# A change to a kernel

A Trainium2 kernel in raw Bass. Each change is traced through the code before it is run; then its result is given, and at the end why.

## The inputs

From the reference program:

~~~python
D_MODEL = 1024
BATCH = 1
SEQ = 256
DEPTH = 1
HEAD_DIM = 64
N_HEADS = D_MODEL // HEAD_DIM
N_FOX_HEADS = N_HEADS // 2
N_SB_HEADS = N_HEADS - N_FOX_HEADS
FOX_WIDTH = N_FOX_HEADS * HEAD_DIM
SB_WIDTH = N_SB_HEADS * HEAD_DIM
MIX_WIDTH = FOX_WIDTH + SB_WIDTH
IN_COLS = 3 * FOX_WIDTH + N_FOX_HEADS + 3 * SB_WIDTH
D_FF = ((8 * D_MODEL // 3 + 127) // 128) * 128
CONV_WIDTH = 3
BLOCK_Q = 128
EPS = 1e-6
DEPTH_2 = 2
N_MIXERS = 2
N_HEADS_2 = 8
HEAD_DIM_2 = D_MODEL // N_HEADS_2
ATTN_WIDTH = N_HEADS_2 * HEAD_DIM_2
BLOCK = 256
TOPK_BLOCKS = 3
QUERY_CHUNK = 32
D_FF_2 = int(math.ceil((8 * D_MODEL / 3) / 256) * 256)
N_ATTN_LAYERS = (DEPTH_2 + 1) // 2
N_CONV_LAYERS = DEPTH_2 // 2
_drawn_inputs = setup_inputs
def setup_inputs(seed=0):
    out = dict(first_inputs(seed))
    for name, value in second_inputs(seed + 1).items():
        if name != "x":
            out[name + "_2"] = value
    return out
def setup_inputs(seed=0):
    import zlib
    import numpy as np
    out = dict(_drawn_inputs(seed))
    spreads = {}
    factors = {'conv_b': 4.444, 'norm_mix_2': 4.657, 'norm_ffn_2': 6.76, 'q_gain_2': 8.0, 'k_gain_2': 8.0}
    for name, (base, spread) in spreads.items():
        noise = np.random.default_rng([zlib.crc32(name.encode()), seed]).standard_normal(out[name].shape)
        drawn = base * np.exp(spread * noise) if base else spread * noise
        out[name] = __import__('jax').numpy.asarray(drawn.astype(out[name].dtype))
    for name, factor in factors.items():
        out[name] = (out[name] * factor).astype(out[name].dtype)
    return out
~~~

## The kernel

This version passes the check below. Parts that the changes do not touch are left out, as marked.

~~~python
from contextlib import ExitStack
import concourse.bass as bass
from concourse import mybir
F32 = mybir.dt.float32
F32R = mybir.dt.float32r
ACT = mybir.ActivationFunctionType
ALU = mybir.AluOpType
AX = mybir.AxisListType
P = 128
T = 256
D = 1024
KT = D // P
FF = 2816
FT = FF // P
CW = 256
UNIT = 4 * CW
# ... lines 17 to 19 left out
IN1, OUT1, UP1, DOWN1 = 0, 12, 16, 38
QKV, OUT2, UP2, DOWN2 = 49, 61, 65, 87
IN3, OUT3, UP3, DOWN3, CHUNKS = 98, 110, 114, 136, 147
RAW = 4
SPLIT = 4
PAIRS = FF // CW
ADA = 24
ADA_W = 2048
V_ATTN, V_FOX, V_SB, V_FFN, V_FINAL, V_MIX2, V_FFN2 = 0, 8, 12, 16, 24, 32, 48
# ... lines 29 to 39 left out
VALUES1 = [(3, 1), (4, 0), (4, 1), (5, 0), (6, 1), (7, 0), (7, 1), (8, 0),
           (9, 0), (9, 1), (10, 0), (10, 1), (12, 0), (12, 1), (13, 0), (13, 0)]
SCORES2 = [(3, 0), (4, 0), (5, 0), (6, 0), (8, 0), (9, 0), (11, 0), (11, 1)]
PROBS2 = [(4, 0), (5, 0), (6, 0), (7, 0), (9, 0), (10, 0), (11, 1), (12, 1)]
VALUES2 = [(5, 0), (6, 0), (8, 0), (8, 1), (11, 0), (11, 1), (12, 1), (13, 1)]
# ... lines 45 to 50 stand in the diff
def at(const, step, i):
    return const if i is None else i * step + const
def heads_at(plan, c, h):
    return [head for head, slot in enumerate(plan) if slot == (c, h)]
def cols(const, step, i, size):
    return slice(const, const + size) if i is None else bass.ds(i * step + const, size)
def model_kernel(nc, x, attn_norm_g, w_in, forget_bias, fox_out_g, sb_out_g, w_out, ffn_norm_g, w_up,
# ... lines 58 to 60 left out
    with ctx:
        def sb(name, shape, dt=F32, stack=ctx):
            return stack.enter_context(nc.sbuf_tensor(name, shape, dt))
        def sem(name):
            return ctx.enter_context(nc.semaphore(name))
        w_raw = sb("w_raw", [P, RAW, 2 * UNIT])
        w_hi = sb("w_hi", [P, SPLIT, UNIT], F32R)
        w_lo = sb("w_lo", [P, SPLIT, UNIT], F32R)
        res = sb("res", [P, KT, T])
        act_hi = sb("act_hi", [P, KT, T], F32R)
        act_lo = sb("act_lo", [P, KT, T], F32R)
# ... lines 72 to 74 left out
        mod = sb("mod", [P, 2, 6 * KT])
        gain2 = sb("gain2", [P, 4, KT])
        silu_c = sb("silu_c", [P, KT])
        silu_e = sb("silu_e", [P, KT])
# ... lines 79 to 87 left out
        before = sb("before", [P, 2, P])
# ... lines 89 to 92 left out
        wf_raw = sb("wf_raw", [P, KT, 8])
        wf_hi = sb("wf_hi", [P, KT, 8], F32R)
        wf_lo = sb("wf_lo", [P, KT, 8], F32R)
# ... lines 96 to 101 left out
        phase = ExitStack()
        scr = sb("scr", [P, KT, T], stack=phase)
# ... lines 104 to 111 left out
        phase = ExitStack()
# ... lines 113 to 129 left out
        phase = ExitStack()
        hid_hi = sb("hid_hi", [P, FT, T], F32R, stack=phase)
        hid_lo = sb("hid_lo", [P, FT, T], F32R, stack=phase)
        conv = sb("conv", [P, 4, T], stack=phase)
        gated = sb("gated", [P, 2, T], stack=phase)
        hidden = sb("hidden", [P, 2, T], stack=phase)
        phase.close()
        phase = ExitStack()
        ot_hi = sb("ot_hi", [P, KT, T], F32R, stack=phase)
        ot_lo = sb("ot_lo", [P, KT, T], F32R, stack=phase)
        q2 = sb("q2", [P, KT, T], stack=phase)
        k2 = sb("k2", [P, KT, T], stack=phase)
        v2 = sb("v2", [P, 2, D], stack=phase)
        logit2 = sb("logit2", [P, 2, 3 * P], stack=phase)
        prob2 = sb("prob2", [P, 2, 3 * P], stack=phase)
        prob2_t = sb("prob2_t", [P, 2, 3 * P], stack=phase)
        h_sq = sb("h_sq", [P, 2 * T], stack=phase)
        h_a = sb("h_a", [P, 2 * T], stack=phase)
        h_y = sb("h_y", [P, 2 * T], stack=phase)
        h_t = sb("h_t", [P, 2 * T], stack=phase)
        phase.close()
        cgate, short, bprod = q2[:, 0:2, :], q2[:, 2:4, :], q2[:, 4:6, :]
        cu = q2[:, 6:8, :]
        bank = [ctx.enter_context(nc.psum_tensor(f"bank{n}", [P, 512], F32)) for n in range(8)]
        w_landed = [sem(f"w_landed{n}") for n in range(RAW)]
# ... lines 155 to 160 stand in the diff
        ada_zero = sem("ada_zero")
        ada_red = sem("ada_red")
        mod_done = sem("mod_done")
        x_landed = sem("x_landed")
        g_landed = sem("g_landed")
# ... lines 166 to 174 left out
        res_ready = sem("res_ready")
        sq_ready = sem("sq_ready")
# ... lines 177 to 222 left out
        hid_lo_r = sem("hid_lo_r")
# ... lines 224 to 249 left out
        def unit(buf, u):
            return buf[:, u % SPLIT, :]
        def raw_half(c, h):
            return w_raw[:, c % RAW, h * UNIT:(h + 1) * UNIT]
        def vcol(tile, n, step=0, i=None):
            return vec[:, tile, cols(n, step, i, 1)]
        order1 = [(kind, base + CW * g) for q, k, v in ((("fq", 0), ("fk", 512), ("fv", 1024)),
# ... lines 257 to 259 left out
        for n, c in enumerate(QK_AT):
            order2[c] = (("k", D), ("q", 0))[n % 2][0], (D, 0)[n % 2] + CW * (n // 2)
        for n, c in enumerate(V_AT):
            order2[c] = "v", 2 * D + CW * n
        order3 = [(kind, base + CW * g) for g in range(4) for kind, base in (("c", D), ("u", 2 * D), ("b", 0))]
        def rows(a, k=None):
            a = a if k is None else a[:, k, :]
            return a.rearrange("a (k p) -> (a k) p", p=P)
        vectors = [(0, V_FOX, rows(fox_out_g)), (0, V_SB, rows(sb_out_g)),
                   (0, V_FFN, rows(ffn_norm_g)), (0, V_FINAL, final_norm_g.rearrange("(k p) -> k p", p=P)),
                   (0, V_MIX2, rows(norm_mix_2)), (0, V_FFN2, rows(norm_ffn_2)), (0, V_QG, q_gain_2),
                   (0, V_KG, k_gain_2), (0, V_C, rows(c_2)), (3, 0, rows(b_ada_2)),
                   (V_CONVB[0], V_CONVB[1], rows(conv_b))]
        vectors += [(0, V_CONV2 + KT * k, rows(conv_w_2, k)) for k in range(3)]
        vectors += [(*V_TAP[k], rows(conv_w, k)) for k in range(3)]
        block = ctx.enter_context(nc.Block())
        @block.sync
        def _(sp):
            def wide(w):
                return w.rearrange("(k p) n -> p k n", p=P)
            def load(c, src, i=None):
                if c >= RAW:
                    sp.wait_ge(lo_ready, at(2 * (c - RAW) + 2, 8, i))
                dst = w_raw[:, c % RAW, :].rearrange("p (k n) -> p k n", n=src.shape[2])
                sp.dma_start(dst, src).then_inc(w_landed[c % RAW], 16)
            def load_gated(c0, w, straight):
                def pair(c, p, i):
                    for n in range(2):
                        load(c + n, w[:, :, cols(n * FF + CW * p, 2 * CW, i, CW)], i)
                for p in range(straight):
                    pair(c0 + 2 * p, p, None)
                with sp.Fori(0, (PAIRS - straight) // 2) as i:
                    for j in range(2):
                        pair(c0 + 2 * (straight + j), straight + j, i)
            def load_out(c0, w):
# ... lines 295 to 305 stand in the diff
            w = wide(w_in[0])
            for n, (_, col) in enumerate(order1):
                load(IN1 + n, w[:, :, col:col + CW])
                if n == 1:
                    for tile, row, src in vectors:
                        sp.dma_start(v_in[row:row + src.shape[0], tile, :], src).then_inc(v_landed, 16)
            load_out(OUT1, wide(w_out[0]))
            load_gated(UP1, wide(w_up[0]), 1)
            load_down(DOWN1, wide(w_down[0]))
            w = wide(w_qkv_2[0])
            for n, (_, col) in enumerate(order2):
                load(QKV + n, w[:, :, col:col + CW])
            load_out(OUT2, wide(w_o_2[0]))
            load_gated(UP2, wide(w_gate_up_2[0]), 3)
            load_down(DOWN2, wide(w_down_2[0]))
            w = wide(w_in_2[0])
            for n, (_, col) in enumerate(order3):
                load(IN3 + n, w[:, :, col:col + CW])
            load_out(OUT3, wide(w_out_2[0]))
            load_gated(UP3, wide(w_gate_up_2[1]), 1)
            load_down(DOWN3, wide(w_down_2[1]))
# ... lines 327 to 331 left out
        def _(pool):
# ... lines 333 to 351 left out
            for l in range(2):
                for s in range(3):
                    def fetch(j, i=None):
                        pool.dma_start(ada_raw[:, j, :], w_ada_2[l][cols(j * P, 2 * P, i, P), s * ADA_W:(s + 1) * ADA_W]
# ... lines 356 to 378 left out
        def _(act):
            def split(c, i=None):
                act.wait_ge(w_landed[c % RAW], at(16 * (c // RAW + 1), 16, i))
                for h in range(2):
                    split_unit(c, h, i)
            def split_unit(c, h, i=None):
                u = 2 * c + h
                if h == 0:
                    act.wait_ge(w_landed[c % RAW], at(16 * (c // RAW + 1), 16, i))
                if u >= SPLIT:
                    act.wait_ge(unit_done, at(u - SPLIT + 1, 8, i))
                act.activation(unit(w_hi, u), raw_half(c, h), ACT.Copy).then_inc(hi_ready, 1)
            def squares(n, version):
                for j in range(4):
                    act.wait_ge(res_ready, 4 * version + j + 1)
                    act.activation(scr[:, 2 * j:2 * j + 2, :], res[:, 2 * j:2 * j + 2, :],
                                   ACT.Square).then_inc(sq_ready, 1)
            def norm(n, m=None, shift=None, late=None):
                if late is not None:
                    split_unit(*late)
                act.wait_ge(na_ready, n + 1)
                act.activation(n_y[:], n_a[:], ACT.Ln, scale=-2.0).then_inc(ln_ready, 1)
                act.wait_ge(ln_ready, n + 1)
                act.activation(n_y[:], n_y[:], ACT.Exp, scale=-0.5).then_inc(y_ready, 1)
                if n in (1, 4, 6):
                    act.preload_act_table_set(SILU_SET)
                if m is None:
                    return
                for j in range(4):
                    act.wait_ge(hx_ready, 8 * m + 2 * j + 2)
                    if shift is None:
                        act.activation(act_hi[:, 2 * j:2 * j + 2, :], scr[:, 2 * j:2 * j + 2, :],
                                       ACT.Copy).then_inc(h_hi, 2)
                    else:
                        for k in (2 * j, 2 * j + 1):
                            act.activation(act_hi[:, k, :], scr[:, k, :], ACT.Identity,
                                           bias=shift(k)).then_inc(h_hi, 1)
            def gated_pair(c, pair, p, i, convolve):
                gate, val = bank[2 * (p % 2)], bank[2 * (p % 2) + 1]
                act.wait_ge(unit_done, at(2 * c + 4, 8, i))
                if convolve:
                    for q in range(4):
                        src = (gate, val)[q // 2][:, (q % 2) * T:(q % 2 + 1) * T]
                        f = (q // 2) * FT + 2 * p + q % 2
                        act.activation(conv[:, q, :], src, ACT.Identity, bias=vcol(2, 44 + f, 4, i),
                                       scale=vcol(2, f, 4, i)).then_inc(cv_lin, 1)
# ... lines 425 to 430 left out
                act.activation(hid_hi[:, cols(2 * p, 4, i, 2), :], hidden[:], ACT.Copy).then_inc(hid_hi_r, 1)
            def gated_layer(c0, pair0, straight, convolve):
                def step(c, pair, p, i):
                    split(c + 2, i)
                    split(c + 3, i)
                    gated_pair(c, pair, p, i, convolve)
                for p in range(straight):
                    step(c0 + 2 * p, pair0 + p, p, None)
                with act.Fori(0, (PAIRS - straight) // 2) as i:
                    for j in range(2):
                        p = straight + j
                        step(c0 + 2 * p, pair0 + p, p, i)
            def down_layer(c0):
                act.preload_act_table_set(LOG_EXP_SET)
                def rows(d, i=None):
# ... lines 446 to 461 stand in the diff
            squares(0, 0)
            act.wait_ge(f_landed, 32)
            act.activation(wf_hi[:], wf_raw[:], ACT.Copy).then_inc(wf_ready, 1)
            split_unit(0, 0)
            norm(0, 0, late=(0, 1))
            split(1)
            act.wait_ge(vec_ready, 4)
            act.activation(silu_e[:], vec[:, 0, V_C:V_C + KT], ACT.Exp, scale=-1.0).then_inc(silu_r, 1)
# ... lines 470 to 515 left out
            def forget_move(group):
                for n in range(4 * group, 4 * group + 4):
                    row, src = 64 * (1 - n % 2), slice(n % 2 * T, (n % 2 + 1) * T)
# ... lines 519 to 534 left out
            def output_hi(g):
                for j in (2 * g, 2 * g + 1):
                    act.wait_ge(ot_turned, j + 1)
                    for k in (2 * j, 2 * j + 1):
                        dst = fox_hi[:, k, :] if g == 0 else act_hi[:, k, :]
                        ins = act.activation(dst, bank[2 + j][:, (k % 2) * T:(k % 2 + 1) * T], ACT.Copy,
                                             scale=vcol(0, V_FOX + k))
                    ins.then_inc(ot1_hi, 1)
            for c in range(14):
                for h in range(2):
# ... lines 545 to 550 left out
                    split_unit(c + 2, h)
# ... lines 552 to 557 left out
                        output_rms(0)
                    if (c, h) == (10, 1):
                        output_hi(0)
            output_squares(1)
            output_rms(1)
# ... lines 563 to 577 stand in the diff
                if n:
                    act.wait_ge(qk_ss, n)
                act.activation(h_sq[:], src, ACT.Square)
                dst = (k2, q2)[n % 2][:, 2 * (n // 2):2 * (n // 2) + 2, :]
                act.activation(dst, src.rearrange("p (t n) -> p t n", n=T), ACT.Copy).then_inc(qk_sq, 1)
# ... lines 583 to 603 left out
            for c in range(15):
                for h in range(2):
                    split_unit(QKV + c + 2, h)
                    if h == 0 and c - 1 in QK_AT:
                        head_rms(QK_AT.index(c - 1))
# ... lines 609 to 621 stand in the diff
                if c % 3 == 1:
                    act.wait_ge(cu_ready, g + 1)
                    for t in range(2):
                        act.activation(short[:, t, :], cu[:, t, :], ACT.Identity, bias=0.0,
                                       scale=vcol(0, V_CONV2 + 2 * KT + 2 * g + t)).then_inc(sc_lin, 1)
                if c % 3 == 2:
                    act.wait_ge(sc_out, g + 1)
# ... lines 629 to 637 stand in the diff
                act.wait_ge(out_turned, 2 * t + 1)
                act.activation(o_sb[:, t, 0:512], bank[2 * t][:, :], ACT.Copy).then_inc(out_ready[t], 1)
        @block.vector
        def _(dve):
            seq = [0]
# ... lines 643 to 646 left out
            def split_unit(c, h, i=None):
                u = 2 * c + h
                dve.wait_ge(hi_ready, at(u + 1, 8, i))
                dve.tensor_tensor(unit(w_lo, u), raw_half(c, h), unit(w_hi, u).bitcast(F32),
                                  ALU.subtract).then_inc(lo_ready, 1)
            def split(c, i=None):
                for h in range(2):
                    split_unit(c, h, i)
            def ada(n, i=None):
                s, k = n % ADA // 8, n % 8
                if n % 8 == 0 or i is not None:
# ... lines 658 to 661 left out
                dve.scalar_tensor_tensor(ada_acc[:, s, :], ada_raw[:, n % 2, :], silu_c[:, cols(k, ada_step[0], i, 1)],
                                         ada_acc[:, s, :], ALU.mult, ALU.add).then_inc(ada_used, 1)
            ada_step = [4]
            def norm(n, gain, shift=None, version=None, late=None):
                dve.wait_ge(ss_ready, n + 1)
                dve.tensor_scalar(n_a[:], bank[SUM_BANK[n]][:, 0:T], -0.5 / D, -0.5 * EPS, ALU.mult,
                                  ALU.add).then_inc(na_ready, 1)
                if late is not None:
                    split_unit(*late)
                dve.wait_ge(y_ready, n + 1)
                link(dve.tensor_tensor(n_t[:], n_y[:], n_y[:], ALU.mult))
                link(dve.tensor_tensor(n_t[:], n_t[:], n_a[:], ALU.mult))
                link(dve.scalar_tensor_tensor(rstd[:], n_t[:], 1.5, n_y[:], ALU.add, ALU.mult))
                def part(k):
                    dst = scr if version is None else res
                    ins = dve.scalar_tensor_tensor(dst[:, k, :], res[:, k, :], gain(k), rstd[:], ALU.mult, ALU.mult)
                    if version is None:
                        ins.then_inc(hx_ready, 1)
                    elif k % 2:
                        ins.then_inc(res_ready, 1)
                def rest(j):
                    dve.wait_ge(h_hi, 8 * hn[0] + 2 * j + 2)
                    pair = slice(2 * j, 2 * j + 2)
                    if shift is None:
                        dve.tensor_tensor(act_lo[:, pair, :], scr[:, pair, :], act_hi[:, pair, :].bitcast(F32),
                                          ALU.subtract).then_inc(h_lo, 1)
                    else:
                        for k in (2 * j, 2 * j + 1):
                            ins = dve.scalar_tensor_tensor(act_lo[:, k, :], scr[:, k, :], shift(k),
                                                           act_hi[:, k, :].bitcast(F32), ALU.add, ALU.subtract)
                        ins.then_inc(h_lo, 1)
                for j in range(4):
                    part(2 * j)
                    part(2 * j + 1)
                    if version is None and j:
                        rest(j - 1)
                if version is None:
                    rest(3)
                    hn[0] += 1
# ... lines 701 to 711 stand in the diff
                if gate is None:
                    link(dve.tensor_tensor(res[:, pair, :], src[:].rearrange("p (t n) -> p t n", n=T), res[:, pair, :],
                                           ALU.add))
                else:
                    for t in range(2):
# ... lines 717 to 721 left out
            def gated_pair(c, pair, p, i, convolve):
                gate, val = bank[2 * (p % 2)], bank[2 * (p % 2) + 1]
                if convolve:
                    for half, (src, done) in enumerate(((gate, gate_conv), (val, val_conv))):
                        dve.wait_ge(cv_lin, at(4 * pair + 2 * half + 2, 8, i))
                        for tap in (1, 0):
                            lag = 2 - tap
                            for q in (2 * half, 2 * half + 1):
# ... lines 730 to 733 left out
                                ins = dve.scalar_tensor_tensor(conv[:, q, lag:T], src[:, (q % 2) * T:(q % 2 + 1) * T - lag],
                                                               vcol(tile, base + f, 4, i), conv[:, q, lag:T],
# ... lines 736 to 744 left out
                if pair or i is not None:
                    dve.wait_ge(hid_lo_r, at(pair, 2, i))
                dve.tensor_tensor(hidden[:], value, gated[:], ALU.mult).then_inc(prod_ready, 1)
                dve.wait_ge(hid_hi_r, at(pair + 1, 2, i))
                kt = cols(2 * p, 4, i, 2)
                dve.tensor_tensor(hid_lo[:, kt, :], hidden[:], hid_hi[:, kt, :].bitcast(F32),
                                  ALU.subtract).then_inc(hid_lo_r, 1)
            def gated_layer(c0, pair0, straight, convolve, ada0=None):
                def step(c, pair, p, i, j=None):
                    split(c + 2, i)
                    split(c + 3, i)
                    if ada0 is not None and i is not None:
                        ada(ada0 + j, i)
                    gated_pair(c, pair, p, i, convolve)
                for p in range(straight):
                    step(c0 + 2 * p, pair0 + p, p, None)
                ada_step[0] = 2
                with dve.Fori(0, (PAIRS - straight) // 2) as i:
                    for j in range(2):
                        p = straight + j
                        step(c0 + 2 * p, pair0 + p, p, i, j)
                ada_step[0] = 4
            def down_layer(c0, ada0, gate):
                def rows(d, i=None):
# ... lines 769 to 787 stand in the diff
                dve.wait_ge(ada_red, piece + 1)
                link(dve.tensor_tensor(mod[:, l, first:last + 1], bank[7][:, first:last + 1],
                                       vec[:, 3, 6 * KT * l + first:6 * KT * l + last + 1], ALU.add))
                dve.sem_inc(mod_done, 1)
                for n, (sc, g) in enumerate(((SC_M, V_MIX2), (SC_F, V_FFN2))):
                    if first <= sc <= last:
                        link(dve.scalar_tensor_tensor(gain2[:, 2 * l + n, :], mod[:, l, sc:sc + KT], 1.0,
                                                      vec[:, 0, g + KT * l:g + KT * (l + 1)], ALU.add, ALU.mult))
# ... lines 796 to 800 left out
            dve.tensor_copy(vec[:, 0, 0:KT], bank[4][:, 0:KT]).then_inc(g_ready, 1)
            dve.wait_ge(wf_ready, 1)
            dve.tensor_tensor(wf_lo[:], wf_raw[:], wf_hi[:].bitcast(F32), ALU.subtract).then_inc(wf_ready, 1)
            split_unit(0, 0)
            dve.wait_ge(res_ready, 4)
            dve.wait_ge(g_ready, 1)
            norm(0, lambda k: vcol(0, V_ATTN + k), late=(0, 1))
            split(1)
            for n in range(4):
                first = KT if n == 0 else 0
# ... lines 811 to 818 left out
            link(dve.tensor_tensor(silu_c[:], vec[:, 0, V_C:V_C + KT], silu_e[:], ALU.mult))
            def place(c):
# ... lines 821 to 823 left out
                dve.wait_ge(unit_done, 2 * c + 2)
                if kind[1] == "v":
                    base = CW * (c // 3)
                    dve.tensor_copy(v_tok[:, :, base:base + CW], src).then_inc(proj_free, 1)
                elif kind == "sq":
                    dve.tensor_scalar(q_sb[:, 2 * g:2 * g + 2, :], src, 0.125, None, ALU.mult).then_inc(proj_free, 1)
                else:
# ... lines 831 to 833 left out
                    for half in range(2):
                        rows = slice(64 * half, 64 * half + 64)
                        ins = dve.tensor_scalar(pad[rows, 4 * g + half:4 * g + 4:2, :], src[rows], scale, None, ALU.mult)
# ... lines 837 to 900 left out
            def output_lo(g):
                for j in (2 * g, 2 * g + 1):
                    dve.wait_ge(ot1_hi, j + 1)
                    for k in (2 * j, 2 * j + 1):
                        hi, lo = (fox_hi, fox_lo) if g == 0 else (act_hi, act_lo)
                        ins = dve.scalar_tensor_tensor(lo[:, k, :], bank[2 + j][:, (k % 2) * T:(k % 2 + 1) * T],
                                                       vcol(0, V_FOX + k), hi[:, k, :].bitcast(F32), ALU.mult, ALU.subtract)
                    ins.then_inc(ot1_lo, 1)
            EARLY = ((1, 1), (11, 1))
            for c in range(14):
                for h in range(2):
# ... lines 912 to 927 left out
                    split_unit(c + 2, h)
# ... lines 929 to 938 left out
                    if (c, h) in ADA_AT1:
                        ada(ADA_AT1.index((c, h)))
            output_mean(1)
            output_norm(1)
            output_lo(1)
# ... lines 944 to 956 stand in the diff
                a, src = (h_a[:], bank[7][:]) if n % 2 == 0 else (q_rms[:, 0, :], bank[7][:, 0:4])
                dve.tensor_scalar(a, src, -0.5 / P, -0.5 * EPS, ALU.mult, ALU.add).then_inc(qk_a, 1)
            def head_norm(n):
                dve.wait_ge(qk_y, n + 1)
                a, y, t = (h_a[:], h_y[:], h_t[:]) if n % 2 == 0 else (q_rms[:, 0, :], q_rms[:, 1, :], q_rms[:, 2, :])
# ... lines 962 to 966 left out
                else:
                    link(dve.scalar_tensor_tensor(t, t, 1.5, y, ALU.add, ALU.mult))
                    dst = k2[:, 2 * (n // 2):2 * (n // 2) + 2, :]
                    dve.scalar_tensor_tensor(dst, dst, qk_gain[:], t.rearrange("p (t n) -> p t n", n=T),
# ... lines 971 to 993 left out
            for c in range(14):
                for h in range(2):
                    split_unit(QKV + c + 2, h)
                    if h == 0 and c - 1 in QK_AT:
                        head_mean(QK_AT.index(c - 1))
                    if h == 1 and c in V_AT:
                        n = V_AT.index(c)
                        dve.wait_ge(unit_done, 2 * (QKV + c) + 2)
                        dve.tensor_copy(v2[:, :, CW * n:CW * (n + 1)], bank[c % 2][:].rearrange("p (t n) -> p t n", n=T)
                                        ).then_inc(v2_ready, 1)
                    attend2(c, h)
                    if h == 1 and c - 1 in QK_AT:
                        head_norm(QK_AT.index(c - 1))
                    if (c, h) in ADA_AT2:
                        ada(ADA + ADA_AT2.index((c, h)))
# ... lines 1009 to 1019 stand in the diff
                g = c // 3
                src = bank[c % 2][:].rearrange("p (t n) -> p t n", n=T)
                dve.wait_ge(unit_done, 2 * (IN3 + c) + 2)
                if c % 3 == 0:
                    link(dve.tensor_copy(cgate, src))
                    dve.sem_inc(proj_free, 1)
                elif c % 3 == 1:
# ... lines 1027 to 1029 left out
                    for tap in (1, 0):
                        lag = 2 - tap
                        for t in range(2):
# ... lines 1033 to 1036 left out
                            dve.scalar_tensor_tensor(short[:, t, lag:T], cu[:, t, 0:T - lag],
                                                     vcol(0, V_CONV2 + KT * tap + 2 * g + t), short[:, t, lag:T],
                                                     ALU.mult, ALU.add).then_inc(sc_tap, 1)
                else:
# ... lines 1041 to 1044 left out
                    dve.wait_ge(sc_hi, g + 1)
                    pair = slice(2 * g, 2 * g + 2)
                    dve.tensor_tensor(ot_lo[:, pair, :], bprod, ot_hi[:, pair, :].bitcast(F32),
                                      ALU.subtract).then_inc(sc_lo, 1)
            split(OUT3 + 2)
# ... lines 1050 to 1056 stand in the diff
            for t in range(2):
                dve.wait_ge(out_turned, 2 * t + 2)
                dve.tensor_copy(o_sb[:, t, 512:D], bank[2 * t + 1][:, :]).then_inc(out_ready[t], 1)
        @block.tensor
        def _(pe):
            def products(dst, a_hi, a_lo, b_hi, b_lo, start, stop):
                pe.matmul(dst, a_hi, b_hi, start=start, stop=False, skip_group_check=True)
                pe.matmul(dst, a_hi, b_lo, start=False, stop=False, skip_group_check=True)
                return pe.matmul(dst, a_lo, b_hi, start=False, stop=stop, skip_group_check=True)
            def half_chunk(c, h, dst, src_hi, src_lo, i=None, ready=None, moving=False):
                u = 2 * c + h
                pe.wait_ge(lo_ready, at(u + 1, 8, i))
                whi, wlo = unit(w_hi, u), unit(w_lo, u)
                for k in range(4 * h, 4 * h + 4):
                    if ready is not None:
                        ready(k)
                    for t in range(2):
                        o = dst[:, t * T:(t + 1) * T]
                        first, last = k == 0 and t == 0, k == KT - 1
                        if moving:
                            w = slice((k % 4) * CW, (k % 4 + 1) * CW)
                            tok = slice(t * P, (t + 1) * P)
                            ins = products(o, src_hi[:, k, tok], src_lo[:, k, tok], whi[:, w], wlo[:, w], first, last)
                        else:
                            w = slice((k % 4) * CW + t * P, (k % 4) * CW + (t + 1) * P)
                            ins = products(o, whi[:, w], wlo[:, w], src_hi[:, k, :], src_lo[:, k, :], first, last)
                ins.then_inc(unit_done, 1)
            def chunk(c, dst, src_hi, src_lo, i=None, ready=None):
                for h in range(2):
# ... lines 1086 to 1101 stand in the diff
            def square_sums(n):
                for j in range(4):
                    pe.wait_ge(sq_ready, 4 * n + j + 1)
                    for k in (2 * j, 2 * j + 1):
                        ins = pe.matmul(bank[SUM_BANK[n]][:, 0:T], ones[:], scr[:, k, :], start=k == 0, stop=k == KT - 1)
                ins.then_inc(ss_ready, 1)
            def gated_layer(c0, pair0, straight, norm_no):
                def step(c, pair, p, i, ready=None):
                    if pair > 1 or i is not None:
                        pe.wait_ge(prod_ready, at(pair - 1, 2, i))
                    chunk(c, bank[2 * (p % 2)], act_hi, act_lo, i, ready)
                    chunk(c + 1, bank[2 * (p % 2) + 1], act_hi, act_lo, i)
                for p in range(straight):
                    step(c0 + 2 * p, pair0 + p, p, None, operand(norm_no) if p == 0 else None)
                with pe.Fori(0, (PAIRS - straight) // 2) as i:
                    for j in range(2):
                        p = straight + j
                        step(c0 + 2 * p, pair0 + p, p, i)
            def down_layer(c0, pair0):
                def rows(d, i=None):
                    pe.wait_ge(hid_lo_r, at(pair0 + d + 1, 4, i))
                    for h in range(2):
                        u = 2 * (c0 + d) + h
                        pe.wait_ge(lo_ready, at(u + 1, 8, i))
                        kt = 2 * d + h
                        for o in range(KT):
                            w = slice(o * P, (o + 1) * P)
                            ins = products(bank[4 + o // 2][:, (o % 2) * T:(o % 2 + 1) * T], unit(w_hi, u)[:, w],
# ... lines 1130 to 1140 stand in the diff
                if piece:
                    pe.wait_ge(mod_done, piece)
                for m in range(first, last + 1):
                    ins = pe.matmul(bank[7][:, m:m + 1], ada_acc[:, m // 16, m % 16 * P:(m % 16 + 1) * P], ones[:, 0:1],
# ... lines 1145 to 1154 left out
            pe.transpose(bank[4][:, 0:KT], v_in[0:KT, 0, :], ident[0:KT, 0:KT]).then_inc(g_turned, 1)
# ... lines 1156 to 1161 left out
            def forget_rows():
                pe.wait_ge(wf_ready, 2)
                for k in range(KT):
                    pe.wait_ge(h_lo, k // 2 + 1)
                    ins = products(bank[2][0:8, 0:T], wf_hi[:, k, :], wf_lo[:, k, :], act_hi[:, k, :], act_lo[:, k, :],
                                   k == 0, k == KT - 1)
# ... lines 1168 to 1223 left out
            def weighted_values(h):
# ... lines 1225 to 1227 left out
                d = slice(64 * (h % 8), 64 * (h % 8) + 64)
# ... lines 1229 to 1262 left out
            def out1_chunk(n, h):
# ... lines 1264 to 1267 left out
                output_chunk(OUT1, n, h, lambda k: (fox_hi if k < 4 else act_hi)[:, k, :],
                             lambda k: (fox_lo if k < 4 else act_lo)[:, k, :],
                             lambda k: pe.wait_ge(ot1_lo, k // 2 + 1))
            for c in range(14):
                if 2 <= c < 12:
                    pe.wait_ge(proj_free, c - 1)
                for h in range(2):
                    if c < 12:
                        half_chunk(c, h, bank[c % 2], act_hi, act_lo, ready=operand(0) if c == 0 else None,
# ... lines 1277 to 1294 left out
            gated_layer(UP1, 0, 1, 1)
            down_layer(DOWN1, 0)
# ... lines 1297 to 1312 left out
            def attend2(c, half):
                for s in heads_at(SCORES2, c, half):
# ... lines 1315 to 1318 left out
                    pe.matmul(b[:, 0:P], q2[:, s, 0:P], k2[:, s, 0:P], start=True, stop=True)
                    pe.matmul(b[:, P:3 * P], q2[:, s, P:T], k2[:, s, :], start=True, stop=True).then_inc(s2_done, 1)
# ... lines 1321 to 1339 left out
            def out2_chunk(n, h):
# ... lines 1341 to 1344 left out
                output_chunk(OUT2, n, h, lambda k: ot_hi[:, k, :], lambda k: ot_lo[:, k, :],
                             lambda k: pe.wait_ge(o2_lo, k + 1))
            for c in range(16):
# ... lines 1348 to 1352 left out
                for h in range(2):
                    if c < 12:
                        half_chunk(QKV + c, h, bank[c % 2], act_hi, act_lo, ready=operand(2) if c == 0 else None,
# ... lines 1356 to 1363 left out
            gated_layer(UP2, PAIRS, 3, 3)
            down_layer(DOWN2, PAIRS)
            square_sums(5)
            mod_sums(4)
            for c in range(12):
                if c >= 2:
                    pe.wait_ge(proj_free, 12 + c - 1)
                chunk(IN3 + c, bank[c % 2], act_hi, act_lo, ready=operand(4) if c == 0 else None)
            pe.wait_ge(proj_free, 24)
            for n in range(4):
                for h in range(2):
                    output_chunk(OUT3, n, h, lambda k: ot_hi[:, k, :], lambda k: ot_lo[:, k, :],
# ... lines 1376 to 1379 left out
            gated_layer(UP3, 2 * PAIRS, 1, 5)
            down_layer(DOWN3, 2 * PAIRS)
# ... lines 1382 to 1405 left out
~~~

## The check

Each version is built for the chip and then run in the instruction-level simulator with its race detector on. The run must end, and the outputs must be finite and agree with the reference within bounds. A version can fail by a data race, a semaphore race, a deadlock, NaN or inf, wrong values, a read of memory that it has not written, or a refusal by the build. The simulator fills memory that was never written with NaN and refuses most reads of bytes that still belong to an earlier tile.

## Change 1, to the kernel above

~~~diff
--- before.py
+++ after.py
@@ -45,6 +45,7 @@
 ADA_AT1 = [(1, 0), (1, 1), (2, 1), (3, 1), (4, 0), (4, 1), (5, 1), (6, 1), (7, 0), (7, 1), (10, 0), (10, 1),
            (11, 1), (12, 0), (12, 1)]
 ADA_AT2 = [(0, 0), (2, 0), (5, 0), (7, 0), (8, 0), (10, 0), (12, 0), (13, 0)]
+BANKS_DONE = {OUT1: 0, DOWN1: 1, OUT2: 4, DOWN2: 5, OUT3: 8, DOWN3: 9}
 QK_AT, V_AT = (0, 1, 2, 3, 5, 6, 8, 9), (4, 7, 10, 11)
 SH_M, SC_M, G_M, SH_F, SC_F, G_F = (KT * n for n in range(6))
 PIECES = ((0, 0, 15), (0, 16, 31), (0, 32, 47), (1, 0, 15), (1, 16, 31), (1, 32, 39), (1, 40, 47))
@@ -155,6 +156,7 @@
         hi_ready = sem("hi_ready")
         lo_ready = sem("lo_ready")
         unit_done = sem("unit_done")
+        bank_done = sem("bank_done")
         proj_free = sem("proj_free")
         ada_landed = [sem(f"ada_landed{n}") for n in range(2)]
         ada_used = sem("ada_used")
@@ -295,11 +297,12 @@
                 for n in range(4):
                     load(c0 + n, w[:, 4 * (n // 2):4 * (n // 2) + 4, n % 2 * 2 * CW:(n % 2 + 1) * 2 * CW])
             def load_down(c0, w):
-                for d in range(3):
+                for d in range(2):
                     load(c0 + d, w[:, 2 * d:2 * d + 2, :])
                 with sp.Fori(0, 2) as i:
                     for j in range(4):
-                        load(c0 + 3 + j, w[:, cols(6 + 2 * j, 8, i, 2), :], i)
+                        load(c0 + 2 + j, w[:, cols(4 + 2 * j, 8, i, 2), :], i)
+                load(c0 + 10, w[:, 20:22, :])
             for t in range(2):
                 sp.dma_start(x_in[:, t, :], x[0, t * P:(t + 1) * P, :]).then_inc(x_landed, 16)
             sp.dma_start(v_in[0:KT, 0, :], rows(attn_norm_g)).then_inc(g_landed, 16)
@@ -446,16 +449,17 @@
                     if d:
                         split_unit(c0 + d + 1, 1, i)
                     split_unit(c0 + d + 2, 0, i)
-                for d in range(3):
-                    rows(d)
+                rows(0)
+                rows(1)
                 if c0 == DOWN3:
-                    for d in range(3, 9):
+                    for d in range(2, 9):
                         rows(d)
                     split_unit(c0 + 10, 1)
                     return
                 with act.Fori(0, 2) as i:
                     for j in range(4):
-                        rows(3 + j, i)
+                        rows(2 + j, i)
+                split_unit(c0 + 11, 1)
             act.preload_act_table_set(LOG_EXP_SET)
             act.dma_start(wf_raw[:], w_in[0].rearrange("(k p) n -> p k n", p=P)[:, :, 1536:1544]).then_inc(f_landed, 16)
             act.dma_start(fbias[:], forget_bias.rearrange("a n -> n a")).then_inc(f_landed, 16)
@@ -563,15 +567,16 @@
             act.wait_ge(unit_done, 2 * OUT1)
             output_hi(1)
             split(OUT1 + 4)
-            split_unit(OUT1 + 5, 0)
             squares(1, 1)
-            norm(1, 1, late=(UP1 + 1, 1))
+            norm(1, 1, late=(UP1 + 1, 0))
+            split_unit(UP1 + 1, 1)
             gated_layer(UP1, 0, 1, True)
             down_layer(DOWN1)
             squares(2, 2)
-            norm(2, late=(QKV + 1, 1))
+            norm(2, late=(QKV + 1, 0))
             squares(3, 3)
             norm(3, 2, shift=lambda k: mod[:, 0, SH_M + k:SH_M + k + 1])
+            split_unit(QKV + 1, 1)
             def head_squares(n):
                 act.wait_ge(unit_done, 2 * (QKV + QK_AT[n]) + 2)
                 src = bank[QK_AT[n] % 2][:, :]
@@ -609,13 +614,14 @@
                     if h == 1 and c in QK_AT:
                         head_squares(QK_AT.index(c))
                     attend2(c, h)
-            split_unit(UP2 + 1, 0)
             squares(4, 4)
-            norm(4, 3, shift=lambda k: mod[:, 0, SH_F + k:SH_F + k + 1], late=(UP2 + 1, 1))
+            norm(4, 3, shift=lambda k: mod[:, 0, SH_F + k:SH_F + k + 1], late=(UP2 + 1, 0))
+            split_unit(UP2 + 1, 1)
             gated_layer(UP2, PAIRS, 3, False)
             down_layer(DOWN2)
             squares(5, 5)
-            norm(5, 4, shift=lambda k: mod[:, 1, SH_M + k:SH_M + k + 1], late=(IN3 + 1, 1))
+            norm(5, 4, shift=lambda k: mod[:, 1, SH_M + k:SH_M + k + 1], late=(IN3 + 1, 0))
+            split_unit(IN3 + 1, 1)
             for c in range(12):
                 split(IN3 + c + 2)
                 g = c // 3
@@ -629,9 +635,9 @@
                     act.activation(ot_hi[:, 2 * g:2 * g + 2, :], bprod, ACT.Copy).then_inc(sc_hi, 1)
             for n in range(3):
                 split(OUT3 + n + 2)
-            split_unit(OUT3 + 5, 0)
             squares(6, 6)
-            norm(6, 5, shift=lambda k: mod[:, 1, SH_F + k:SH_F + k + 1], late=(UP3 + 1, 1))
+            norm(6, 5, shift=lambda k: mod[:, 1, SH_F + k:SH_F + k + 1], late=(UP3 + 1, 0))
+            split_unit(UP3 + 1, 1)
             gated_layer(UP3, 2 * PAIRS, 1, False)
             down_layer(DOWN3)
             for t in range(2):
@@ -701,11 +707,13 @@
             hn = [0]
             def add_up(c0, gate=None):
                 for n in (2, 3):
-                    split_unit(c0 + n + 2, 0)
                     if n == 2:
-                        split_unit(c0 + n + 2, 1)
-                    dve.wait_ge(unit_done, 2 * (c0 + n) + 2)
+                        split(c0 + 4)
                     for j in (2 * n - 4, 2 * n - 3):
+                        if j == 2:
+                            dve.wait_ge(bank_done, BANKS_DONE[c0] + 1)
+                        else:
+                            dve.wait_ge(unit_done, 2 * (c0 + n) + 2)
                         update(bank[j], j, gate)
             def update(src, j, gate):
                 pair = slice(2 * j, 2 * j + 2)
@@ -769,19 +777,23 @@
                     if d:
                         split_unit(c0 + d + 1, 1, i)
                     split_unit(c0 + d + 2, 0, i)
-                for d in range(3):
-                    rows(d)
+                rows(0)
+                rows(1)
                 if c0 == DOWN3:
-                    for d in range(3, 9):
+                    for d in range(2, 9):
                         rows(d)
                     split_unit(c0 + 10, 1)
                 else:
                     with dve.Fori(0, 2) as i:
                         for j in range(4):
                             ada(ada0 + j, i)
-                            rows(3 + j, i)
-                dve.wait_ge(unit_done, 2 * (c0 + 11))
+                            rows(2 + j, i)
+                    split_unit(c0 + 11, 1)
                 for j in range(4):
+                    if j < 3:
+                        dve.wait_ge(bank_done, BANKS_DONE[c0] + j + 1)
+                    else:
+                        dve.wait_ge(unit_done, 2 * (c0 + 11))
                     update(bank[4 + j], j, gate)
             def modulation(piece):
                 l, first, last = PIECES[piece]
@@ -944,13 +956,15 @@
             for n in range(len(ADA_AT1), 16):
                 ada(n)
             add_up(OUT1)
-            norm(1, lambda k: vcol(0, V_FFN + k), late=(UP1 + 1, 1))
+            norm(1, lambda k: vcol(0, V_FFN + k), late=(UP1 + 1, 0))
+            split_unit(UP1 + 1, 1)
             modulation(0)
             gated_layer(UP1, 0, 1, True)
             down_layer(DOWN1, 16, None)
-            norm(2, lambda k: vcol(0, V_FINAL + k), version=3, late=(QKV + 1, 1))
+            norm(2, lambda k: vcol(0, V_FINAL + k), version=3, late=(QKV + 1, 0))
             modulation(1)
             norm(3, lambda k: gain2[:, 0, k:k + 1], shift=lambda k: mod[:, 0, SH_M + k:SH_M + k + 1])
+            split_unit(QKV + 1, 1)
             modulation(2)
             def head_mean(n):
                 dve.wait_ge(qk_ss, n + 1)
@@ -1009,11 +1023,13 @@
                     for s in heads_at(SCORES2, c, h):
                         weights2(s)
             add_up(OUT2, lambda k: mod[:, 0, G_M + k:G_M + k + 1])
-            norm(4, lambda k: gain2[:, 1, k:k + 1], shift=lambda k: mod[:, 0, SH_F + k:SH_F + k + 1], late=(UP2 + 1, 1))
+            norm(4, lambda k: gain2[:, 1, k:k + 1], shift=lambda k: mod[:, 0, SH_F + k:SH_F + k + 1], late=(UP2 + 1, 0))
+            split_unit(UP2 + 1, 1)
             modulation(3)
             gated_layer(UP2, PAIRS, 3, False, ADA + 8)
             down_layer(DOWN2, ADA + 16, lambda k: mod[:, 0, G_F + k:G_F + k + 1])
-            norm(5, lambda k: gain2[:, 2, k:k + 1], shift=lambda k: mod[:, 1, SH_M + k:SH_M + k + 1], late=(IN3 + 1, 1))
+            norm(5, lambda k: gain2[:, 2, k:k + 1], shift=lambda k: mod[:, 1, SH_M + k:SH_M + k + 1], late=(IN3 + 1, 0))
+            split_unit(IN3 + 1, 1)
             modulation(4)
             for c in range(12):
                 split(IN3 + c + 2)
@@ -1050,7 +1066,8 @@
             split(OUT3 + 3)
             add_up(OUT3, lambda k: mod[:, 1, G_M + k:G_M + k + 1])
             modulation(5)
-            norm(6, lambda k: gain2[:, 3, k:k + 1], shift=lambda k: mod[:, 1, SH_F + k:SH_F + k + 1], late=(UP3 + 1, 1))
+            norm(6, lambda k: gain2[:, 3, k:k + 1], shift=lambda k: mod[:, 1, SH_F + k:SH_F + k + 1], late=(UP3 + 1, 0))
+            split_unit(UP3 + 1, 1)
             modulation(6)
             gated_layer(UP3, 2 * PAIRS, 1, False)
             down_layer(DOWN3, None, lambda k: mod[:, 1, G_F + k:G_F + k + 1])
@@ -1086,16 +1103,25 @@
                     half_chunk(c, h, dst, src_hi, src_lo, i, ready)
             def output_chunk(c0, n, h, k_hi, k_lo, ready=None):
                 u = 2 * (c0 + n) + h
+                if n == 3 and h == 0:
+                    return
                 pe.wait_ge(lo_ready, u + 1)
-                for r in range(2):
-                    k = 4 * (n // 2) + 2 * h + r
-                    if ready is not None:
-                        ready(k)
-                    for o in range(4):
-                        w = slice(r * 2 * CW + o * P, r * 2 * CW + (o + 1) * P)
-                        dst = bank[2 * (n % 2) + o // 2][:, (o % 2) * T:(o % 2 + 1) * T]
-                        ins = products(dst, unit(w_hi, u)[:, w], unit(w_lo, u)[:, w], k_hi(k), k_lo(k),
-                                       k == 0 and o % 2 == 0, k == KT - 1)
+                tiles = range(2) if n < 3 else range(-2, 2)
+                for outputs in (range(4),) if n < 3 else (range(2), range(2, 4)):
+                    for r in tiles:
+                        k = 4 * (n // 2) + 2 * h + r
+                        if ready is not None and outputs[0] == 0:
+                            ready(k)
+                        w_unit = u if r >= 0 else u - 1
+                        for o in outputs:
+                            w = slice(r % 2 * 2 * CW + o * P, r % 2 * 2 * CW + (o + 1) * P)
+                            dst = bank[2 * (n % 2) + o // 2][:, (o % 2) * T:(o % 2 + 1) * T]
+                            ins = products(dst, unit(w_hi, w_unit)[:, w], unit(w_lo, w_unit)[:, w], k_hi(k), k_lo(k),
+                                           k == 0 and o % 2 == 0, k == KT - 1)
+                        if n == 3 and outputs[0] == 2 and r == -1:
+                            ins.then_inc(unit_done, 1)
+                    if n == 3 and outputs[0] == 0:
+                        ins.then_inc(bank_done, 1)
                 ins.then_inc(unit_done, 1)
             def operand(n):
                 return lambda k: pe.wait_ge(h_lo, 4 * n + k // 2 + 1) if k % 2 == 0 else None
@@ -1130,11 +1156,24 @@
                                            unit(w_lo, u)[:, w], hid_hi[:, cols(kt, 8, i, 1), :], hid_lo[:, cols(kt, 8, i, 1), :],
                                            kt == 0 and o % 2 == 0, False)
                         ins.then_inc(unit_done, 1)
-                for d in range(3):
-                    rows(d)
+                rows(0)
+                rows(1)
                 with pe.Fori(0, 2) as i:
                     for j in range(4):
-                        rows(3 + j, i)
+                        rows(2 + j, i)
+                pe.wait_ge(hid_lo_r, pair0 + 11)
+                pe.wait_ge(lo_ready, 2 * (c0 + 11))
+                for j in range(4):
+                    for h in range(2):
+                        u, kt = 2 * (c0 + 10) + h, 20 + h
+                        for o in (2 * j, 2 * j + 1):
+                            w = slice(o * P, (o + 1) * P)
+                            ins = products(bank[4 + j][:, (o % 2) * T:(o % 2 + 1) * T], unit(w_hi, u)[:, w],
+                                           unit(w_lo, u)[:, w], hid_hi[:, kt, :], hid_lo[:, kt, :], False, h == 1)
+                        if j == 3:
+                            ins.then_inc(unit_done, 1)
+                    if j < 3:
+                        ins.then_inc(bank_done, 1)
             def mod_sums(piece):
                 l, first, last = PIECES[piece]
                 pe.wait_ge(ada_used, ADA * l + 8 * (last // 16 + 1))
~~~

### Trace

1. The hunks in diff order.
   - `BANKS_DONE`: base counts per layer, for a new semaphore `bank_done`.
   - SP `load_down`: straight chunks 0 and 1, loop chunks 2..9, last chunk 10.
   - ACT `down_layer`: rows 0 and 1 straight, loop 2..9, then `split_unit(c0 + 11, 1)`.
   - ACT sequence: each `late` becomes half 0, with half 1 after the norm. The `split_unit(.., 0)` ahead of `squares` is removed before UP1, UP2 and UP3.
   - DVE `add_up`: `split(c0 + 4)`. Update j=2 waits on `bank_done`, j=3 on `unit_done`.
   - DVE `down_layer`: the same row split, with updates j=0..2 on `bank_done`.
   - DVE sequence: the same `late` shift.
   - PE `output_chunk`: n=3 is done in one call, bank 2 first and then bank 3.
   - PE `down_layer`: row 10 is issued bank by bank over banks 4..7.

2. Do the weight loads still cover everything once? `cols(4 + 2 * j, 8, i, 2)` gives k-tiles 4..11 for i=0 and 12..19 for i=1, in chunks 2..5 and 6..9. Then `w[:, 20:22, :]` goes to chunk 10. Four chunks per trip match RAW=4 and the 16 added to each `w_landed`. Tiles 0..21 are covered once.

3. Is the unit order on ACT and DVE still consecutive? Rows(0) splits (c0+2,0). Middle row 5 splits (c0+6,1),(c0+7,0). Row 9 splits (c0+10,1),(c0+11,0). Then come (c0+11,1), late (c0+12,0) and (c0+12,1). For DOWN1, c0+11 = 49 = QKV, so late is (QKV+1,0), as written. DOWN3 stops at (c0+10,1) through row 8. Both engines agree, and `hi_ready` and `lo_ready` keep counting units.

4. Could the down layer block? PE waits for `lo_ready >= 2*(c0+11)`, met by row 9's (c0+10,1). ACT's unit 2c0+23 needs `unit_done >= 2c0+20`, exactly rows 0..9. Late unit 2c0+24 needs 2c0+21, given at j=3, h=0, the last reader of that slot. The final unit then gives 2c0+22, which is DVE's wait for j=3. No cycle appears.

5. `bank_done` counts: OUT gives one and DOWN gives three per layer. The bases 0, 1, 4, 5, 8, 9 follow, and the end is 12. Only PE increments it, in order, so each threshold has one meaning.

6. PE n=3 arithmetic. With h=1, `k = 4 + 2 + r` for r=-2..1 gives 4,5,6,7. `w_unit` is u-1,u-1,u,u, and `r % 2` is 0,1,0,1. The first pass has o=0,1 in bank 2, the second o=2,3 in bank 3. All starts are false and stop falls at k=7. `unit_done` first rises after r=-1 of the second pass, when unit u-1 has no reader left, and then at the end. Matmuls complete in program order, as the Trainium skill's tensor engine page says, so `bank_done` means bank 2 is finished. DVE reading bank 2 while PE writes bank 3 is on different banks.

7. Values for U = 2*(c0+3): units U+2 and U+3 need `unit_done` U-1 and U, available after n=2. Late U+4 needs U+1, met by the increment in pass two. U+5 needs U+2. This closes without a hang.

8. What else did the old wait in `add_up` protect? Before, j=2 waited for `unit_done >= 2*(c0+3)+2`, so every matmul of n=3 had finished, with all its operand reads. Now `bank_done` comes after pass one only, and pass two again reads `k_hi(k), k_lo(k)` for k=4..7. The update of j=2 makes res pair 2 and raises `res_ready`. ACT's `squares` then passes `4 * version + 3` and writes `scr[:, 4:6, :]`.

9. Does `scr` share bytes with those operands? It is allocated with `stack=phase` right after a fresh `ExitStack()`. `hid_hi` and later `ot_hi` also come first in their phases, each after a close where printed. The close of the scr phase lies in the omitted lines 104 to 111. Separate phase stacks serve only to reuse space, so the layout puts all three at one base. `scr` is 8*256*4 = 8192 bytes, `ot_hi` the same 8192, so scr tile k lies on `ot_hi` tile k.

10. Down layer against this overlay: row 10 reads hid tiles 20 and 21. In `hid_hi` they sit at bytes 20480..22527, and in `hid_lo` at 43008 and up. `scr` ends at 8192, over hid tiles 0..7, read in rows 0..3. PE finished those before `bank_done`. The early squares are harmless there.

11. OUT1: for k=4..7 the lambda takes `act_hi` and `act_lo`, allocated on `ctx`, not in a phase. The squares of version 1 do not touch them.

12. OUT2: the operands are `ot_hi[:, k, :]`. Pass two reads tiles 4,5,6,7 after `bank_done` = 5. Meanwhile DVE passes `BANKS_DONE[OUT2] + 1` = 5, updates res pair 2, and ACT in `squares(4, 4)` writes `scr[:, 4:6, :]`, the bytes of `ot_hi` tiles 4 and 5. Is any other wait in between? ACT's last split before it is UP2's second half, which needs only `unit_done` U. The removed `split_unit(UP2 + 1, 0)` waited for U+1, and its half now comes in `norm`, after the squares. DVE's `split(c0 + 4)` also needs only n=2. Nothing printed orders the write after pass two's reads.

13. Was the old scheme clean under the same overlay? Squares j=0,1 ran during n=3 and wrote tiles 0..3, whose last readers were n=0,1. Tiles 4..7 waited for n=3 whole. That fits the overlay exactly, and the change breaks only j=2. OUT3 repeats the pattern with version 6, later.

14. Other early accesses: `n_a`, `n_y` and `rstd` start behind `ss_ready`, which PE raises after all its work. `mod_sums` in bank 7 still precedes its DVE reader through `ada_red`.

15. Weighing: counts, slots and PSUM banks close. The forecast is a data race in OUT2, ACT's write of `scr[:, 4:6]` against PE's second-pass reads of `ot_hi[:, 4:6]`. It is unordered on every schedule and so visible to the race detector even if timing were kind. The doubt is the unseen close of the scr phase.

Verdict before the run: it fails with a data race (chance of passing: 20 in 100).

### Result

The version failed with a data race.

~~~text
RaceCondition: Single-core race (core 0)
WRITE(scr) without proper synchronization with prior op READ(ot_hi) which is PE instruction #3456, but this WRITE is only synchronized with PE instructions through #3450.
Prior Instruction I-6985 :  PE Matmult out=[dt.float32@bank3_set+256:[[512, 128], [1, 256]]] in=[dt.float32r@ot_hi_set+1024:[[2048, 128], [1, 256]], dt.float32r@w_lo_set+384:[[4096, 128], [1, 128]]] start_tensor_calc=False stop_tensor_calc=False tile_size=(128, 128) tile_position=(0, 0) 
Current Instruction I-1565 : ACT Activation wait:S[res_ready]>=19 out=[dt.float32@scr_set+1024:[[2048, 128], [1, 512]]] in=[dt.float32@res_set+1024:[[2048, 128], [1, 512]], 0, 1, 0] func=ActivationFunctionType.Square  update:S[sq_ready]++1
~~~

## Trying a fix

Step 12 found this. `res_ready` >= 19 is version 4, j=2. #3450 ends pass one, and #3456 is pass two's `w_lo` product for k=4, o=3. The write needs the `unit_done` increment after r=-1. `squares(6, 6)` has the same slip for OUT3.

~~~diff
--- before.py
+++ after.py
@@ -392,6 +392,8 @@
                     act.wait_ge(unit_done, at(u - SPLIT + 1, 8, i))
                 act.activation(unit(w_hi, u), raw_half(c, h), ACT.Copy).then_inc(hi_ready, 1)
-            def squares(n, version):
+            def squares(n, version, tiles_read=None):
                 for j in range(4):
+                    if j == 2 and tiles_read is not None:
+                        act.wait_ge(unit_done, tiles_read)
                     act.wait_ge(res_ready, 4 * version + j + 1)
                     act.activation(scr[:, 2 * j:2 * j + 2, :], res[:, 2 * j:2 * j + 2, :],
@@ -615,5 +617,5 @@
                         head_squares(QK_AT.index(c))
                     attend2(c, h)
-            squares(4, 4)
+            squares(4, 4, 2 * UP2 - 1)
             norm(4, 3, shift=lambda k: mod[:, 0, SH_F + k:SH_F + k + 1], late=(UP2 + 1, 0))
             split_unit(UP2 + 1, 1)
@@ -636,5 +638,5 @@
             for n in range(3):
                 split(OUT3 + n + 2)
-            squares(6, 6)
+            squares(6, 6, 2 * UP3 - 1)
             norm(6, 5, shift=lambda k: mod[:, 1, SH_F + k:SH_F + k + 1], late=(UP3 + 1, 0))
             split_unit(UP3 + 1, 1)
~~~

The counts are 129 and 227, each given by the first increment of pass two, after every read of tiles 4 and 5 and before any need for ACT's squares, so no cycle forms. Tiles 6 and 7 still follow the final increment through DVE's update of j=3. DVE keeps its early update after `bank_done`. The remaining risk is a fault in left-out lines or in the down layers that this race hid; the printed slot counts close. Chance of passing: 86 in 100.

The patched version passed the check.

The passing run confirms that OUT2's race is gone; the patched version was not run on a chip. The patch cures the fault: ACT's write at j=2 now follows the last reads of tiles 4 and 5. It gives up the overlap of that write with pass two's products for k=4 and 5, while DVE's early update stays. The same mend for OUT3, in `squares(6, 6, 2 * UP3 - 1)`, was not tested alone.

## Why change 1 failed

The rule comes from the code and the message: `scr` and `ot_hi` share bytes, so an ACT write to `scr` needs a semaphore path from PE's last read of those bytes. Before the change, DVE's wait for `2 * (c0 + n) + 2` ahead of residual pair 2 covered all of n = 3, and so protected these reads. A second wait was lost too: `split_unit(UP2 + 1, 0)` stood ahead of ACT's `squares(4, 4)` and waited for `unit_done` 129, which the old n = 3 gave after its h = 0 half, the last reads of tiles 4 and 5. The patch restores that count ahead of j=2.

On a chip the accesses are equally unordered. The Trainium skill's architecture page calls unsynchronized access to the same memory a real hazard. Whether data would actually be spoiled was not run.

The trace in hindsight. The forecast was right. Step 12 decided it, and step 8 had already found what the old wait protected.

Step 9 rested on left-out lines for the close of the `scr` phase; the failing run settles the overlay of `scr` on `ot_hi`. Step 14's claim about `ada_red` also rests on partly unseen lines; the patched version raised no complaint there.

Step 13 names the old protection correctly. Its repetition in OUT3, named in step 13, was not reached by the failing run. The patched version adds a wait there as well, so no run shows that race by itself.

To carry over. When a wait on a whole chunk is replaced by an earlier per-bank signal, list the operand reads that the old wait also covered. Then check whether any write to those bytes, through the same tensor or another one placed over them, follows the new signal with no other wait that orders it after the reads.
